# A change to a kernel

A Trainium2 kernel in raw Bass. Each change is traced through the code before it is run; then its result is given, and at the end why.

## The inputs

From the reference program:

~~~python
D_MODEL = 2048
BATCH = 1
SEQ = 256
DEPTH = 1
CHUNK = 64
MEM_LEN = 256
MIX = D_MODEL
EPS = 1e-6
NEG = -1e30
MLA_HEADS = 6
MLA_NOPE = 128
MLA_ROPE = 64
MLA_V = 128
MLA_Q_RANK = 512
MLA_KV_RANK = 256
ROPE_THETA = 10000.0
Q_BLOCK = 128
SSM_INNER = 768
SSM_HEAD_DIM = 64
SSM_HEADS = SSM_INNER // SSM_HEAD_DIM
SSM_GROUPS = 2
SSM_STATE = 128
SSM_CONV = 4
SSM_CONV_DIM = SSM_INNER + 2 * SSM_GROUPS * SSM_STATE
SWA_HEADS = 8
SWA_KV_HEADS = 2
SWA_HEAD_DIM = 64
SWA_WINDOW = 128
SWA_WINDOW_CHUNKS = SWA_WINDOW // CHUNK
X_HEADS = 4
X_HEAD_DIM = 128
D_FF = 5632
FFN_CONV = 3
MLA_COLS = MLA_Q_RANK + MLA_KV_RANK + MLA_ROPE
SSM_COLS = SSM_INNER + SSM_CONV_DIM + SSM_HEADS
SWA_COLS = (SWA_HEADS + 2 * SWA_KV_HEADS) * SWA_HEAD_DIM
IN_COLS = MLA_COLS + SSM_COLS + SWA_COLS
OUT_COLS = MLA_HEADS * MLA_V + SSM_INNER + SWA_HEADS * SWA_HEAD_DIM
kernel_name = "hybrid_mla_ssd_swa_stream_encoder"
~~~

The reference program's inputs, by name, type and shape:

~~~text
x: float32 [1, 256, 2048]
mem: float32 [1, 256, 2048]
positions: int32 [1, 256]
norm_mix: float32 [1, 2048]
w_in: float32 [1, 2048, 3660]
mla_q_norm: float32 [1, 512]
mla_w_uq: float32 [1, 512, 1152]
mla_kv_norm: float32 [1, 256]
mla_w_ukv: float32 [1, 256, 1536]
mla_out_norm: float32 [1, 768]
ssm_conv_w: float32 [1, 4, 1280]
ssm_conv_b: float32 [1, 1280]
ssm_dt_bias: float32 [1, 12]
ssm_a_log: float32 [1, 12]
ssm_d: float32 [1, 12]
ssm_norm: float32 [1, 768]
swa_sinks: float32 [1, 8]
swa_out_norm: float32 [1, 512]
w_out: float32 [1, 2048, 2048]
norm_cross: float32 [1, 2048]
norm_mem: float32 [1, 2048]
cross_wq: float32 [1, 2048, 512]
cross_wkv: float32 [1, 2048, 1024]
cross_wo: float32 [1, 512, 2048]
norm_ffn: float32 [1, 2048]
ffn_w_up: float32 [1, 2048, 11264]
ffn_conv_w: float32 [1, 3, 11264]
ffn_conv_b: float32 [1, 11264]
ffn_w_down: float32 [1, 5632, 2048]
norm_final: float32 [2048]
~~~

## The kernel

This version passes the check below. Parts that the changes do not touch are left out, as marked.

~~~python
from contextlib import ExitStack
import numpy as np
import concourse.bass as bass
from concourse import mybir
F32, F32R, I32 = mybir.dt.float32, mybir.dt.float32r, mybir.dt.int32
ALU, ACT, AX = mybir.AluOpType, mybir.ActivationFunctionType, mybir.AxisListType
P = 128
T = 256
TT = T // P
D = 2048
KD = D // P
M = 256
EPS = 1e-6
NEG = -1e30
FF = 5632
FT = FF // P
RING = 3
CH = 2048
MLA_H, NOPE, ROPE, VD = 6, 128, 64, 128
SSM_H = 12
SWA_H, SWA_D = 8, 64
X_H, X_D = 4, 128
COL_KR, COL_Z, COL_XBC, COL_DT, COL_Q = 768, 832, 1600, 2880, 2892
N_XK, N_XV, N_CQ, N_KRDT, N_XBC, N_QKV, N_ZA, N_U, N_ZB, N_OUT, N_WQ, N_WO, N_FFN = 0, 4, 8, 14, 15, 25, 31, 34, 38, 41, 57, 61, 65
GROUP = 12
GROUPS = FT // 4
V_MIX, V_CROSS, V_FFN, V_CQ, V_CKV, V_MLA, V_SSM, V_SWA, V_CB = 0, 16, 32, 48, 52, 54, 60, 66, 70
V_ROWS_A = 80
V_CW = V_ROWS_A
V_FW = V_CW + 40
# ... lines 31 to 33 left out
C_ID, C_ONE, C_MLA, C_SWA, C_CAUSAL, C_INV, C_SGN = 0, 128, 256, 640, 1024, 1408, 1409
C_ALL = 1410
A_MLA, A_X = SWA_H, SWA_H + MLA_H
# ... lines 37 to 42 left out
        for t, (lo, nk) in enumerate(((0, P), (P, T))):
# ... lines 44 to 56 left out
def products(n):
    extra = {N_U: 3, N_U + 1: 3, N_U + 2: 6, N_U + 3: 1}
    return n + 1 + sum(v for m, v in extra.items() if m <= n)
class Signal:
    def __init__(self, sem):
        self.sem, self.n = sem, 0
class Engine:
    def __init__(self, eng):
        self.eng, self.last = eng, None
    def mark(self, ins, signal):
        ins.then_inc(signal.sem, 1)
        signal.n = signal.n + 1
        self.last = signal
    def settle(self):
        self.eng.wait_ge(self.last.sem, self.last.n)
def encoder(nc, x, mem, positions, norm_mix, w_in, mla_q_norm, mla_w_uq, mla_kv_norm, mla_w_ukv, mla_out_norm,
# ... lines 73 to 76 left out
    with ctx:
# ... lines 78 to 80 left out
        def S(name):
            if name not in signals:
                signals[name] = Signal(ctx.enter_context(nc.semaphore(name)))
            return signals[name]
        raw = sb("raw", [P, RING, CH])
        hi = sb("hi", [P, RING, CH], F32R)
        lo = sb("lo", [P, RING, CH], F32R)
        uh = sb("uh", [P, KD, T], F32R)
        ul = sb("ul", [P, KD, T], F32R)
        ch = sb("ch", [P, 6, T], F32R)
        cl = sb("cl", [P, 6, T], F32R)
        tab = sb("tab", [P, C_ALL])
        vecs = sb("vecs", [P, V_ALL])
        small = sb("small", [P, 112])
        arena = sb("arena", [P, 20400])
        bank = [ctx.enter_context(nc.psum_tensor(f"bank{i}", [P, 512], F32)) for i in range(8)]
        ident, ones = tab[:, C_ID:C_ID + P], tab[:, C_ONE:C_ONE + P]
# ... lines 98 to 112 left out
        convraw, convacc = at(4096, RING, T), at(4864, RING, T)
# ... lines 114 to 134 left out
        mems, xs, junk = at(2560, TT, D), at(6656, TT, D), at(10752, D)
# ... lines 136 to 139 left out
        junk_v = at(15104, D)
        mem_diag, x_diag = at(17152, TT, P), at(17408, TT, P)
        mem_scale = at(17664, T)
        hres = at(2048 + 14000, TT, D)
        hwork = at(6144, TT, D)
        hjunk = at(2048, 4, 512)
# ... lines 146 to 148 left out
        gfin = at(13568, D)
        hf_diag, hf_scale = at(12800, TT, P), at(15616, T)
        s_ss, s_var, s_std, s_r, s_t = 0, 2, 4, 6, 8
        s_dcol, s_sink, s_nsink = 10, 16, 24
        s_cols = 32
        s_dall = 96
        stat = sb("stat", [P, 2, 8])
        pick = sb("pick", [SSM_H, SSM_H], F32R)
        acum_h = sb("acum_h", [SSM_H, T], F32R)
        acum_l = sb("acum_l", [SSM_H, T], F32R)
        mem_r = sb("mem_r", [P, TT])
        mixed = sb("mixed", [P, 4, 6])
# ... lines 161 to 166 stand in the diff
            def raw_free(n):
                sp.wait_ge(S("lo_ready").sem, n - RING + 1)
            def load(n, src, shape, slot=None, off=0):
                slot = n % RING if slot is None else slot
                size = int(np.prod(shape))
                dst = raw[:, slot, off:off + size]
                if len(shape) == 2:
                    dst = dst.rearrange("p (a b) -> p a b", b=shape[1])
                    sp.dma_start(dst, src).then_inc(S(f"raw_landed{slot}").sem, 16)
                else:
                    dst = dst.rearrange("p (a b c) -> p a b c", b=shape[1], c=shape[2])
                    sp.dma_start(dst, src).then_inc(S(f"raw_landed{slot}").sem, 16)
            def rows(w):
                return w[0].rearrange("(k p) c -> p k c", p=P)
            for q in range(4):
                sp.dma_start(mems[:, :, q * 512:(q + 1) * 512],
                             mem[0].rearrange("(t p) d -> p t d", p=P)[:, :, q * 512:(q + 1) * 512]).then_inc(S(f"mem_landed{q}").sem, 16)
                if q % 2:
                    half = q // 2
                    sp.dma_start(raw[:, 0, half * CH // 2:(half + 1) * CH // 2].rearrange("p (a b) -> p a b", b=P),
                                 rows(cross_wkv)[:, half * KD // 2:(half + 1) * KD // 2, 0:P]).then_inc(
                                     S("raw_landed0" if half else "first_landed").sem, 16)
            for q in range(4):
                sp.wait_ge(S(f"mem_landed{q}").sem, 16)
# ... lines 191 to 195 left out
            sp.dma_start(tab[:, 2 * P:], table[:, 2 * P:]).then_inc(vectors, 16)
            at_row = 0
            for v, n in ((norm_mix, 16), (norm_cross, 16), (norm_ffn, 16), (mla_q_norm, 4),
                         (mla_kv_norm, 2), (mla_out_norm, 6), (ssm_norm, 6), (swa_out_norm, 4), (ssm_conv_b, 10)):
                sp.dma_start(vrows[at_row:at_row + n, 0, :], v.rearrange("l (r c) -> (l r) c", c=P)).then_inc(vectors, 16)
                at_row += n
            sp.dma_start(vrows[0:40, 1, :], ssm_conv_w[0].rearrange("k (r c) -> (k r) c", c=P)).then_inc(vectors, 16)
            for k in range(3):
                sp.dma_start(vrows[0:2 * FT, 2 + k, :], ffn_conv_w[0, k].rearrange("(r c) -> r c", c=P)).then_inc(vectors, 16)
            sp.dma_start(vrows[0:2 * FT, 5, :], ffn_conv_b[0].rearrange("(r c) -> r c", c=P)).then_inc(vectors, 16)
            for t in range(TT):
                sp.dma_start(xs[:, t, :], x[0, t * P:(t + 1) * P, :]).then_inc(S("x_landed").sem, 16)
            sp.dma_start(posi.bitcast(I32), positions[0].partition_broadcast(P)).then_inc(S("pos_landed").sem, 16)
            sp.dma_start(small[:, s_dall:s_dall + SSM_H], ssm_d[0].partition_broadcast(P)).then_inc(S("params_landed").sem, 16)
            sp.dma_start(small[:, s_sink:s_sink + SWA_H], swa_sinks[0].partition_broadcast(P)).then_inc(S("params_landed").sem, 16)
            sp.dma_start(row12[:, 0:1], ssm_dt_bias.rearrange("l h -> h l")).then_inc(S("params_landed").sem, 16)
            sp.dma_start(row12[:, 1:2], ssm_a_log.rearrange("l h -> h l")).then_inc(S("params_landed").sem, 16)
# ... lines 213 to 215 left out
            def load_columns(first, count, w, col):
                v = rows(w)
                with sp.Fori(0, count // RING) as i:
                    for s in range(RING):
                        n = first + s
                        sp.wait_ge(S("lo_ready").sem, i * RING + (n - RING + 1))
                        load(n, v[:, :, bass.ds(i * (RING * P) + (col + s * P), P)], (KD, P))
                for s in range(count // RING * RING, count):
                    raw_free(first + s)
                    load(first + s, v[:, :, col + s * P:col + (s + 1) * P], (KD, P))
            load_columns(N_CQ, 6, w_in, 0)
            raw_free(N_KRDT)
            slot = raw[:, N_KRDT % RING, :].rearrange("p (k c) -> p k c", c=P)
            for lo_, hi_, col in ((0, ROPE, COL_KR), (ROPE, ROPE + SSM_H, COL_DT)):
                sp.dma_start(slot[:, :, lo_:hi_], rows(w_in)[:, :, col:col + hi_ - lo_]).then_inc(
                    S(f"raw_landed{N_KRDT % RING}").sem, 16)
# ... lines 232 to 236 left out
            def load4(n, parts):
                raw_free(n)
                off = 0
                for src, k, h, e in parts:
                    dst = raw[:, n % RING, off:off + k * h * e].rearrange("p (k h e) -> p k h e", h=h, e=e)
                    for kt in range(k):
                        sp.dma_start(dst[:, kt], src[:, kt]).then_inc(S(f"raw_landed{n % RING}").sem, 16)
# ... lines 244 to 249 left out
            for m, (g, cb) in enumerate(OUT_CHUNKS):
                raw_free(N_OUT + m)
                load(N_OUT + m, rows(w_out)[:, 4 * g:4 * g + 4, cb * 512:(cb + 1) * 512], (4, 512))
                if m == 2:
                    sp.wait_ge(S("out_done").sem, A_X)
                    for t in range(TT):
                        sp.dma_start(hres[:, t, :], x[0, t * P:(t + 1) * P, :]).then_inc(S("residual_landed").sem, 16)
# ... lines 257 to 260 left out
                raw_free(N_WO + cb)
                load(N_WO + cb, rows(cross_wo)[:, :, cb * 512:(cb + 1) * 512], (4, 512))
            sp.wait_ge(S("mix_added").sem, 24)
            sp.dma_start(gfin[:, :], norm_final.partition_broadcast(P)).then_inc(S("gfin_landed").sem, 16)
            with sp.Fori(0, GROUPS) as i:
                for c in range(GROUP):
                    n = N_FFN + c
                    sp.wait_ge(S("lo_ready").sem, i * GROUP + (n - RING + 1))
                    if c < 8:
                        col = (c % 2) * FF + (c // 2) * P
                        load(n, rows(ffn_w_up)[:, :, bass.ds(i * (4 * P) + col, P)], (KD, P))
# ... lines 272 to 283 stand in the diff
        def _(act):
            a = Engine(act)
            def split(n, i=None, per=GROUP):
                act.wait_ge(S(f"raw_landed{n % RING}").sem, landed_at(n, i, per))
                if i is not None or n >= RING:
# ... lines 289 to 294 stand in the diff
            def block_squares(name, added, cb, first):
                for t in range(TT):
                    act.wait_ge(S(added).sem, first + t)
                    if cb >= 2:
                        a.settle()
                    a.mark(act.activation(hjunk[:, (TT * cb + t) % 4, :], hres[:, t, cb * 512:(cb + 1) * 512], ACT.Square,
                                          accum_out=parts[:, t, cb:cb + 1]), S(f"{name}_parts"))
            def mixed_root(name, c0, c1):
                act.wait_ge(S(f"{name}_var").sem, 1)
                a.mark(act.activation(mixed[:, 1, c0:c1], mixed[:, 0, c0:c1], ACT.Sqrt), S(f"{name}_std"))
            def mixer_hi(name, src, n, dst_h, g_col):
                a.settle()
                for k in range(n):
                    a.mark(act.activation(dst_h[:, k, :], src[:, k, :], ACT.Copy,
                                          scale=vecs[:, g_col + k:g_col + k + 1]), S(f"{name}_hi"))
            def token_hi(name, g, g_col, b):
                act.wait_ge(S(f"{name}_turned").sem, g + 1)
                for k in (2 * g, 2 * g + 1):
                    a.mark(act.activation(uh[:, k, :], bank[b][:, (k % 2) * T:(k % 2 + 1) * T], ACT.Copy,
                                          scale=vecs[:, g_col + k:g_col + k + 1]), S(f"{name}_hi"))
            def squares(name, src, sq, n):
                a.settle()
                a.mark(act.activation(sq[:, 0:n * T], src.rearrange("p a b -> p (a b)"), ACT.Square), S(f"{name}_sq"))
            def root(name, tmp):
                act.wait_ge(S(f"{name}_var").sem, 1)
                a.mark(act.activation(tmp[:, 1, :], tmp[:, 0, :], ACT.Sqrt), S(f"{name}_std"))
            def feature_hi(name, src, n, dst_h, g_col):
                act.wait_ge(S(f"{name}_scaled").sem, 1)
                for k in range(n):
                    a.mark(act.activation(dst_h[:, k, :], src[:, k, :], ACT.Copy,
                                          scale=vecs[:, g_col + k:g_col + k + 1]), S(f"{name}_hi"))
            def attend_exp(j):
                act.wait_ge(S("negmax_ready").sem, j + 1)
                st = stat[:, j % 2, :]
                if j < A_MLA:
                    for t in range(TT):
                        act.activation(st[:, 4 + t:5 + t], small[:, s_sink + j:s_sink + j + 1], ACT.Exp, bias=st[:, t:t + 1])
                for t in range(TT):
                    c0, c1 = span(j, t)
                    ins = act.activation(ssb[:, j % 2, c0:c1], ssb[:, j % 2, c0:c1], ACT.Exp,
                                         bias=st[:, t:t + 1], accum_out=st[:, 2 + t:3 + t])
                a.mark(ins, S("exp_done"))
            def attend_turned(j):
# ... lines 338 to 341 left out
                a.mark(act.copy(pts[:, j % 2, 0:w], bank[5 + j % 2][:, 0:w]), S("probsT_copied"))
            def attend_out(pair):
                act.wait_ge(S("out_done").sem, 2 * pair + 2)
                if pair < A_MLA // 2:
                    ins = act.copy(o_swa[:, pair, :], bank[7][:, 0:T])
                elif pair < A_X // 2:
                    k = 2 * pair - A_MLA
                    ins = act.copy(o_mla[:, k:k + 2, :], bank[7][:, :].rearrange("p (a b) -> p a b", b=T))
                else:
                    k = 2 * pair - A_X
                    ins = act.copy(ch[:, k:k + 2, :], bank[7][:, :].rearrange("p (a b) -> p a b", b=T))
                a.mark(ins, S("out_copied"))
            def wait_product(n):
                act.wait_ge(S("products_done").sem, products(n))
            def take(n, b, dst):
                wait_product(n)
                a.mark(act.copy(dst, bank[b][:, 0:T]), S("tile_taken"))
# ... lines 359 to 386 left out
            for n in range(N_XV, N_XV + 4):
                if n > N_XV:
                    for g in (2 * (n - N_XV) - 2, 2 * (n - N_XV) - 1):
                        act.wait_ge(S("products_done").sem, products(n - 1))
# ... lines 391 to 410 left out
            def conv_first(n):
                c = n - N_XBC
                wait_product(n)
                if c >= RING:
                    act.wait_ge(S("xbc_ready").sem, c - RING + 1)
                a.mark(act.activation(convacc[:, n % RING, :], bank[n % 3][:, 0:T], ACT.Identity,
                                      scale=vecs[:, V_CW + 30 + c:V_CW + 31 + c], bias=vecs[:, V_CB + c:V_CB + c + 1]), S("conv_first"))
# ... lines 418 to 472 left out
            def take_u(n):
                first = products(n - 1)
# ... lines 475 to 477 left out
                for m, dst in enumerate(dsts):
                    act.wait_ge(S("products_done").sem, first + m + 1)
# ... lines 480 to 502 left out
            act.wait_ge(S("products_done").sem, products(N_OUT - 1))
            mixer_hi("mla", o_mla, 6, uh[:, 10:16, :], V_MLA)
            for n in range(N_OUT + 1, N_OUT + 16):
                cb, step_ = (n - N_OUT - 4) // 3, (n - N_OUT - 4) % 3
                if n == N_OUT + 4:
                    act.wait_ge(S("products_done").sem, products(n - 1))
# ... lines 509 to 517 left out
                if cb >= 1 and step_ == 0:
                    block_squares("hx", "mix_added", cb - 1, 9 + 4 * cb - 2)
# ... lines 520 to 523 left out
            block_squares("hx", "mix_added", 3, 23)
            for g in (6, 7):
                token_hi("hx", g, V_CROSS, hx_bank(g))
            token_root("hx")
# ... lines 528 to 543 left out
            for n in range(N_WO, N_WO + 4):
# ... lines 545 to 549 left out
                if cb >= 1:
                    block_squares("hf", "cross_added", cb - 1, TT * cb - 1)
            for g in (4, 5):
                token_hi("hf", g, V_FFN, g)
            block_squares("hf", "cross_added", 3, 7)
            for g in (6, 7):
                token_hi("hf", g, V_FFN, g)
            token_root("hf")
            def ffn_group(i, last=False):
                def at_turn(v, per):
                    return i * per + v
                def gated_hi(k):
                    act.wait_ge(S("prod_ready").sem, at_turn(k + 1 + 4, 4))
                    a.mark(act.copy(ch[:, k, :], prod[:, :]), S("gated_hi"))
                def first_tap(c):
                    s, v, k = c % 4, c % 2, c // 2
                    act.wait_ge(S("fconv_raw").sem, at_turn(c + 3, 8))
                    act.wait_ge(S("prod_ready").sem, at_turn(k + 3, 4))
                    tile = at_turn(v * FT + k, 4)
                    a.mark(act.activation(cacc[:, s, :], craw[:, s, :], ACT.Identity,
                                          scale=vecs[:, bass.ds(tile + (V_FW + 2 * 2 * FT), 1)],
                                          bias=vecs[:, bass.ds(tile + V_FB, 1)]), S("fconv_first"))
                    if v == 1:
                        act.wait_ge(S("fconv_done").sem, at_turn(2 * k + 1, 8))
                        a.mark(act.activation(sil[:, :], cacc[:, s - 1, :], ACT.Silu), S("silu_ready"))
                    elif k > 0:
                        gated_hi(k - 1)
                for c in range(GROUP):
# ... lines 578 to 597 stand in the diff
            step = S("vector_step")
            def go(ins, signal=None):
                d.mark(ins, signal or step)
                d.settle()
            def split(n, i=None, per=GROUP):
                v = n + 1
                dve.wait_ge(S("hi_ready").sem, v if i is None else i * per + v)
                if i is not None or n >= RING:
                    before = products(n - RING)
# ... lines 607 to 612 stand in the diff
                go(dve.tensor_scalar(t, t, -0.5, 1.5, ALU.mult, ALU.add))
                go(dve.tensor_tensor(r, r, t, ALU.mult), last)
            def token_rsqrt(name, last=None):
                v, sd = small[:, s_var:s_var + 2], small[:, s_std:s_std + 2]
                r, t_ = small[:, s_r:s_r + 2], small[:, s_t:s_t + 2]
                go(dve.tensor_scalar(v, small[:, s_ss:s_ss + 2], 1.0 / D, EPS, ALU.mult, ALU.add), S(f"{name}_var"))
                dve.wait_ge(S(f"{name}_std").sem, 1)
                go(dve.reciprocal(r, sd))
                newton(r, v, t_, last)
            def tile_squares(name, src):
                go(dve.tensor_tensor_reduce(junk_v, src[:, 1, :], src[:, 1, :], 1.0, 0.0, ALU.mult, ALU.add,
                                            small[:, s_ss + 1:s_ss + 2]))
                dve.wait_ge(S(f"{name}_ss").sem, 1)
            def sum_parts(name):
                dve.wait_ge(S(f"{name}_parts").sem, 8)
                go(dve.tensor_reduce(small[:, s_ss:s_ss + 2], parts[:, :, :], AX.X, ALU.add))
            def diagonal(name, diag):
                for t in range(TT):
                    d.mark(dve.tensor_scalar(diag[:, t, :], ident, small[:, s_r + t:s_r + t + 1], None, ALU.mult), S(f"{name}_diagonal"))
            def token_lo(name, g, g_col, b):
                dve.wait_ge(S(f"{name}_hi").sem, 2 * g + 2)
                for k in (2 * g, 2 * g + 1):
                    d.mark(dve.scalar_tensor_tensor(out=ul[:, k, :], in0=bank[b][:, (k % 2) * T:(k % 2 + 1) * T],
                                                    scalar=vecs[:, g_col + k:g_col + k + 1], in1=uh[:, k, :].bitcast(F32),
                                                    op0=ALU.mult, op1=ALU.subtract), S(f"{name}_lo"))
            def feature_var(name, b, tmp, dim):
                dve.wait_ge(S(f"{name}_ss").sem, 1)
                go(dve.tensor_scalar(tmp[:, 0, :], bank[b][:, 0:T], 1.0 / dim, EPS, ALU.mult, ALU.add), S(f"{name}_var"))
            def feature_scale(name, src, n, tmp):
                dve.wait_ge(S(f"{name}_std").sem, 1)
                go(dve.reciprocal(tmp[:, 1, :], tmp[:, 1, :]))
                newton(tmp[:, 1, :], tmp[:, 0, :], tmp[:, 2, :])
                go(dve.tensor_tensor(src, src, tmp[:, 1, :].unsqueeze(1).to_broadcast([P, n, T]), ALU.mult), S(f"{name}_scaled"))
            def feature_lo(name, src, n, dst_h, dst_l, g_col):
                dve.wait_ge(S(f"{name}_hi").sem, n)
                for k in range(n):
                    d.mark(dve.scalar_tensor_tensor(out=dst_l[:, k, :], in0=src[:, k, :], scalar=vecs[:, g_col + k:g_col + k + 1],
                                                    in1=dst_h[:, k, :].bitcast(F32), op0=ALU.mult, op1=ALU.subtract), S(f"{name}_lo"))
            def attend_mask(j):
# ... lines 652 to 656 left out
                if j < A_X:
                    col, scale = (C_SWA, SWA_D ** -0.5) if j < A_MLA else (C_MLA, (NOPE + ROPE) ** -0.5)
                    go(dve.scalar_tensor_tensor(out=s[:, 0:w], in0=b[:, 0:w], scalar=scale, in1=tab[:, col:col + w],
                                                op0=ALU.mult, op1=ALU.add), S("scores_taken"))
                else:
                    for t in range(TT):
                        ins = dve.tensor_scalar(s[:, t * T:(t + 1) * T], b[:, t * T:(t + 1) * T], small[:, s_t + t:s_t + t + 1], None, ALU.mult)
                        d.mark(ins, S("scores_taken") if t == 1 else step)
                    d.settle()
                for t in range(TT):
                    c0, c1 = span(j, t)
                    ins = dve.tensor_reduce(st[:, t:t + 1], s[:, c0:c1], AX.X, ALU.max, negate=True)
                    d.mark(ins, S("negmax_ready") if j >= A_MLA and t == 1 else step)
                if j < A_MLA:
                    d.settle()
                    d.mark(dve.tensor_scalar(st[:, 0:2], st[:, 0:2], small[:, s_nsink + j:s_nsink + j + 1], None, ALU.min), S("negmax_ready"))
# ... lines 673 to 690 left out
            dve.wait_ge(S("hi_ready").sem, 1)
# ... lines 692 to 704 left out
            def take_key(n):
                dve.wait_ge(S("products_done").sem, products(n))
# ... lines 707 to 739 left out
            for n in range(N_XV, N_XV + 4):
                if n > N_XV:
                    for g in (2 * (n - N_XV) - 2, 2 * (n - N_XV) - 1):
                        dve.wait_ge(S("products_done").sem, products(n - 1))
# ... lines 744 to 748 left out
            dve.wait_ge(S("products_done").sem, products(N_XV + 3))
# ... lines 750 to 854 left out
            def take_vm(t):
                dve.wait_ge(S("products_done").sem, products(N_U + 2) + t + 1)
# ... lines 857 to 888 left out
            def mixed_rsqrt(name, groups):
# ... lines 890 to 895 left out
                v, sd, r_, t_ = (mixed[:, k, groups[0][0]:groups[-1][0] + 2] for k in range(4))
                go(dve.reciprocal(r_, sd))
                newton(r_, v, t_)
            def add_mixed(n, pair, cb, c):
                dve.wait_ge(S("products_done").sem, products(n))
# ... lines 901 to 934 left out
            def add_bank(b, t, cb, signal):
                d.mark(dve.tensor_tensor(hres[:, t, cb * 512:(cb + 1) * 512], hres[:, t, cb * 512:(cb + 1) * 512], bank[b][:, :],
                                         ALU.add), signal)
# ... lines 938 to 942 left out
            sum_parts("hx")
            token_rsqrt("hx")
            go(dve.tensor_scalar(small[:, s_t:s_t + 2], small[:, s_r:s_r + 2], X_D ** -0.5, None, ALU.mult))
# ... lines 946 to 953 left out
            def cross_lo(k):
                dve.wait_ge(S("out_copied").sem, A_X // 2 + k + 1)
                d.mark(dve.tensor_tensor(cl[:, 2 * k:2 * k + 2, :], bank[7][:, :].rearrange("p (a b) -> p a b", b=T),
                                         ch[:, 2 * k:2 * k + 2, :].bitcast(F32), ALU.subtract), S("cross_lo"))
# ... lines 958 to 963 left out
            for n in range(N_WO, N_WO + 4):
# ... lines 965 to 969 left out
                dve.wait_ge(S("products_done").sem, products(n))
                for t in range(TT):
                    add_bank(2 * cb + t, t, cb, S("cross_added"))
            for g in range(4, 8):
                token_lo("hf", g, V_FFN, g)
            sum_parts("hf")
            token_rsqrt("hf")
            diagonal("hf", hf_diag)
            split(N_FFN + 2)
# ... lines 979 to 982 left out
            def ffn_group(i, first=False, last=False):
                def at_turn(v, per):
                    return i * per + v
                def filter_rest(c):
                    s, v, k = c % 4, c % 2, c // 2
                    dve.wait_ge(S("fconv_first").sem, at_turn(c + 1, 8))
                    d.settle()
                    for tap in (1, 2):
                        col = at_turn(v * FT + k + (V_FW + (2 - tap) * 2 * FT), 4)
                        go(dve.scalar_tensor_tensor(out=cacc[:, s, tap:T], in0=craw[:, s, 0:T - tap], scalar=vecs[:, bass.ds(col, 1)],
                                                    in1=cacc[:, s, tap:T], op0=ALU.mult, op1=ALU.add),
                           S("fconv_done") if tap == 2 else None)
                    if v == 1:
                        dve.wait_ge(S("silu_ready").sem, at_turn(k + 1, 4))
                        go(dve.tensor_tensor(prod[:, :], sil[:, :], cacc[:, s, :], ALU.mult), S("prod_ready"))
                for c in range(GROUP):
                    n = N_FFN + c
                    if c == 8:
                        filter_rest(7)
# ... lines 1002 to 1024 stand in the diff
            per = {S("lo_ready"): GROUP, S("fconv_done"): 8, S("prod_ready"): 4, S("gated_lo"): 4, S("ffn_added"): 8,
                   S("fconv_raw"): 8, step: 8}
            start = {s: s.n for s in per}
            start[S("prod_ready")], start[S("fconv_raw")] = 4, 2
            for s in per:
                s.n = start[s]
            ffn_group(0, first=True)
            start[S("lo_ready")] -= 1
            with dve.Fori(1, GROUPS - 1) as i:
                for s in per:
                    s.n = i * per[s] + start[s]
                ffn_group(i)
            for s in per:
# ... lines 1038 to 1048 stand in the diff
            def ready(n, i=None, per=0):
                pe.wait_ge(S("lo_ready").sem, n + 1 if i is None else i * per + n + 1)
            def three(dst, wh, wl, xh, xl, start, stop, stationary_x=False):
                if stationary_x:
                    pe.matmul(dst, xh, wh, start=start, stop=False)
                    pe.matmul(dst, xh, wl, start=False, stop=False)
                    return pe.matmul(dst, xl, wh, start=False, stop=stop)
                pe.matmul(dst, wh, xh, start=start, stop=False)
                pe.matmul(dst, wh, xl, start=False, stop=False)
                return pe.matmul(dst, wl, xh, start=False, stop=stop)
            def tile_product(n, b, cols=P, mid=None, lo_signal=None, ks=(0, KD)):
                s = n % RING
                for k in range(*ks):
# ... lines 1062 to 1065 left out
                    last = three(bank[b][0:cols, 0:T], hi[:, s, k * P:k * P + cols], lo[:, s, k * P:k * P + cols],
                                 uh[:, k, :], ul[:, k, :], k == 0, k == KD - 1)
                if ks[1] == KD:
                    last.then_inc(done, 1)
            def row_product(n, xh, xl, k0, b0, start, stop, signal=True, ks=range(4), mid=None):
                s = n % RING
                for t in range(TT):
                    if t == 1 and mid:
                        mid()
                    for k in ks:
                        last = three(bank[b0 + t][:, :], hi[:, s, k * 512:(k + 1) * 512], lo[:, s, k * 512:(k + 1) * 512],
                                     xh[:, k0 + k, t * P:(t + 1) * P], xl[:, k0 + k, t * P:(t + 1) * P],
                                     start and k == ks[0], stop and k == ks[-1], stationary_x=True)
                if signal:
# ... lines 1080 to 1086 left out
            def turn_block(name, added, cb, count, bank_of):
                pe.wait_ge(S(added).sem, count)
                for g in (2 * cb, 2 * cb + 1):
                    for k in (2 * g, 2 * g + 1):
                        for t in range(TT):
                            o = (k % 2) * T + t * P
                            last = pe.transpose(bank[bank_of(g)][:, o:o + P], hres[:, t, k * P:(k + 1) * P], ident)
# ... lines 1094 to 1101 left out
            def spread_scale(name, diag, b):
                pe.wait_ge(S(f"{name}_diagonal").sem, TT)
                for t in range(TT):
                    last = pe.matmul(bank[b][:, t * P:(t + 1) * P], ones, diag[:, t, :], start=True, stop=True)
                last.then_inc(S(f"{name}_spread").sem, 1)
            def token_sums(name, sq, n, col):
                for t in range(TT):
                    for k in range(n):
                        last = pe.matmul(bank[0][:, col + t:col + t + 1], sq[:, k * T + t * P:k * T + (t + 1) * P], ones[:, 0:1],
# ... lines 1111 to 1275 left out
            def latent_values(t, s):
                for b, c0, c1 in ((3 + 2 * t, 0, 512), (4 + 2 * t, 512, 768)):
                    for k in range(2):
                        o = k * MLA_H * VD
                        last = three(bank[b][:, 0:c1 - c0], hi[:, s, o + c0:o + c1], lo[:, s, o + c0:o + c1],
                                     ch[:, 4 + k, t * P:(t + 1) * P], cl[:, 4 + k, t * P:(t + 1) * P], k == 0, k == 1,
                                     stationary_x=True)
# ... lines 1283 to 1356 left out
            for cb in range(4):
                n = N_OUT + cb
                ready(n)
# ... lines 1360 to 1362 left out
                row_product(n, ch, cl, 0, 2 * ((cb + 1) % 4), True, True, mid=mids[cb])
            for cb in range(4):
                n = N_OUT + 4 + 3 * cb
                mla_b, ssm_b = 2 * ((2 * cb + 1) % 4), 2 * ((2 * cb + 2) % 4)
                ready(n)
# ... lines 1368 to 1370 left out
                row_product(n, uh, ul, 10, mla_b, True, False)
                if cb > 0:
                    turn_block("hx", "mix_added", cb - 1, 8 + 4 * cb, hx_bank)
                ready(n + 1)
                row_product(n + 1, uh, ul, 14, mla_b, False, True, signal=False, ks=(0, 1))
# ... lines 1376 to 1380 left out
                row_product(n + 1, ch, cl, -2, ssm_b, True, False, ks=(2, 3))
                ready(n + 2)
                row_product(n + 2, ch, cl, 2, ssm_b, False, True)
            ready(N_WQ)
            pe.wait_ge(S("hx_lo").sem, 12)
            tile_product(N_WQ, WQ_BANKS[0], ks=(0, 12))
            turn_block("hx", "mix_added", 3, 24, hx_bank)
            ready(N_WQ + 1)
            tile_product(N_WQ + 1, WQ_BANKS[1], ks=(0, 12))
            pe.wait_ge(S("hx_lo").sem, 16)
            tile_product(N_WQ, WQ_BANKS[0], ks=(12, 16))
            tile_product(N_WQ + 1, WQ_BANKS[1], ks=(12, 16))
            for n in (N_WQ + 2, N_WQ + 3):
                ready(n)
# ... lines 1395 to 1405 left out
            ready(N_WO)
            row_product(N_WO, ch, cl, 0, 0, True, False, signal=False, ks=range(2))
            both(turn_probs, A_X // 2 + 1)
            ready(N_WO + 1)
            row_product(N_WO + 1, ch, cl, 0, 2, True, False, signal=False, ks=range(2))
            both(head_out, A_X // 2 + 1)
            pe.wait_ge(S("cross_lo").sem, 2)
            for cb in (0, 1):
                row_product(N_WO + cb, ch, cl, 0, 2 * cb, False, True, ks=range(2, 4))
            def turn_hf(cb):
                turn_block("hf", "cross_added", cb, TT * cb + TT, lambda g: g)
            for cb in (2, 3):
# ... lines 1418 to 1424 stand in the diff
                        ready(N_FFN)
                        pe.wait_ge(S("hf_lo").sem, 8)
                        tile_product(N_FFN, 0, ks=(0, 8))
                        turn_hf(3)
                        pe.wait_ge(S("hf_lo").sem, 12)
                        tile_product(N_FFN, 0, ks=(8, 12))
                        ready(N_FFN + 1)
                        tile_product(N_FFN + 1, 1, ks=(0, 12))
                        pe.wait_ge(S("hf_lo").sem, 16)
                        tile_product(N_FFN, 0, ks=(12, KD))
                        spread_scale("hf", hf_diag, 3)
                        tile_product(N_FFN + 1, 1, ks=(12, KD))
                    if first and c < 2:
                        continue
# ... lines 1439 to 1444 stand in the diff
                    row_product(N_FFN + c, ch, cl, 0, FFN_BANKS[c - 8], True, False, signal=False, ks=range(3))
                pe.wait_ge(S("gated_lo").sem, i * 4 + 4)
                for c in (8, 9):
                    row_product(N_FFN + c, ch, cl, 0, FFN_BANKS[c - 8], False, True, ks=range(3, 4))
                for c in (10, 11):
                    ready(N_FFN + c, i, GROUP)
                    if c == 11:
# ... lines 1452 to 1462 stand in the diff
TAKEN_XBC = 7
TAKEN_U = TAKEN_XBC + 16 + 3
N_SSD = 27
N_PAIR = 33
def z_bank(n):
    return n % 3 if n < N_U else (n - N_ZB + 1) % 3
def hx_bank(g):
    return (4, 5, 0, 1)[g % 4]
def pair_of(n):
    if N_PAIR <= n < N_PAIR + A_MLA // 2:
# ... lines 1473 to 1487 left out
def kernel(**inputs):
# ... lines 1489 to 1500 left out
    args.append(nc.dram_tensor("out_0_dram", (1, T, D), F32, kind="ExternalOutput").ap())
# ... lines 1502 to 1504 left out
~~~

## The check

Each version is built for the chip and then run in the instruction-level simulator with its race detector on. The run must end, and the outputs must be finite and agree with the reference within bounds. A version can fail by a data race, a semaphore race, a deadlock, NaN or inf, wrong values, a read of memory that it has not written, or a refusal by the build. The simulator fills memory that was never written with NaN and refuses most reads of bytes that still belong to an earlier tile. The race detector takes semaphore waits and drains, with what follows from them, as order. Queue order serves between TensorE's matmuls and transposes, except in the row-tile case below; on another engine it does not order a compute instruction's write after an earlier compute instruction's read, whatever the distance. It also counts as data races, when nothing orders them, two engines on one PSUM bank and 32-partition quadrant, reads included; two matmuls from different row tiles of one tiling mode into one bank and quadrant; and two Pool instructions in which different Q7 cores both read or both write the same 16 partitions, the cores being counted from each operand's start partition. A wait on an engine's compute instruction covers its earlier compute instructions. Most reads of SBUF or PSUM bytes last written under another tensor's name are refused, padding included.

## Change 1, to the kernel above

~~~diff
--- before.py
+++ after.py
@@ -161,6 +161,8 @@
         parts = sb("parts", [P, TT, 4])
         row12 = sb("row12", [SSM_H, 4])
         assert arena.shape[1] >= 18176 + 768 + 256
+        last_hi = uh[:, 0:8, :].rearrange("p a b -> p (a b)")
+        last_lo_ = uh[:, 8:16, :].rearrange("p a b -> p (a b)")
         block = ctx.enter_context(nc.Block())
         @block.sync
         def _(sp):
@@ -272,12 +274,15 @@
                     else:
                         cb = c - 8
                         load(n, rows(ffn_w_down)[:, bass.ds(i * 4, 4), cb * 512:(cb + 1) * 512], (4, 512))
-            for cb in range(4):
-                for t in range(TT):
-                    sp.wait_ge(S(f"out_ready{t}").sem, cb + 1)
-                    sp.dma_start(out[0, t * P:(t + 1) * P, cb * 512:(cb + 1) * 512],
-                                 hwork[:, t, cb * 512:(cb + 1) * 512]).then_inc(S("out_stored").sem, 16)
-            sp.wait_ge(S("out_stored").sem, 16 * TT * 4)
+            for t in range(TT):
+                for half in range(2):
+                    if t == 1 and half == 1:
+                        sp.wait_ge(S("out_ready_act").sem, 2)
+                    else:
+                        sp.wait_ge(S(f"out_ready{t}").sem, 2 * half + 2)
+                    cols = slice(half * 1024, (half + 1) * 1024)
+                    sp.dma_start(out[0, t * P:(t + 1) * P, cols], hwork[:, t, cols]).then_inc(S("out_stored").sem, 16)
+            sp.wait_ge(S("out_stored").sem, 16 * TT * 2)
         def landed_at(n, i, per):
             return landed(n) if i is None else i * (16 * per // RING) + landed(n)
         @block.scalar
@@ -289,6 +294,18 @@
                     before = products(n - RING)
                     act.wait_ge(S("products_done").sem, before if i is None else i * per + before)
                 a.mark(act.copy(hi[:, n % RING, :], raw[:, n % RING, :]), S("hi_ready"))
+            def last_split(n, i):
+                act.wait_ge(S(f"raw_landed{n % RING}").sem, landed_at(n, i, GROUP))
+                act.wait_ge(S("products_done").sem, i * GROUP + products(N_FFN + 7))
+                a.mark(act.copy(last_hi, raw[:, n % RING, :]), S("hi_ready"))
+            def last_squares(t, cb):
+                act.wait_ge(S("last_added").sem, 4 * t + cb + 1)
+                a.settle()
+                a.mark(act.activation(hjunk[:, (4 * t + cb) % 4, :], hres[:, t, cb * 512:(cb + 1) * 512], ACT.Square,
+                                      accum_out=parts[:, t, cb:cb + 1]), S(f"final_parts{t}"))
+            def last_root(t):
+                act.wait_ge(S(f"final_var{t}").sem, 1)
+                a.mark(act.activation(small[:, s_std + t:s_std + t + 1], small[:, s_var + t:s_var + t + 1], ACT.Sqrt), S(f"final_std{t}"))
             def token_root(name):
                 act.wait_ge(S(f"{name}_var").sem, 1)
                 a.mark(act.activation(small[:, s_std:s_std + 2], small[:, s_var:s_var + 2], ACT.Sqrt), S(f"{name}_std"))
@@ -578,20 +595,24 @@
                     if c == 8:
                         first_tap(7)
                         gated_hi(3)
-                    if not (last and c >= GROUP - 2):
+                    if last and c == GROUP - 3:
+                        last_split(N_FFN + GROUP - 1, i)
+                    elif not (last and c >= GROUP - 2):
                         split(N_FFN + c + 2, i, GROUP)
                     if 0 < c < 8:
                         first_tap(c - 1)
             with act.Fori(0, GROUPS - 1) as i:
                 ffn_group(i)
             ffn_group(GROUPS - 1, True)
-            for cb in range(4):
-                block_squares("final", "ffn_added", cb, 8 * (GROUPS - 1) + TT * cb + 1)
-            token_root("final")
-            act.wait_ge(S("final_r").sem, 1)
-            for cb in range(4):
+            a.mark(act.activation(small[:, 110:111], ones[:, 0:1], ACT.Sqrt), S("root_loaded"))
+            for t in range(TT):
+                for cb in range(4):
+                    last_squares(t, cb)
+                last_root(t)
+            act.wait_ge(S("final_r1").sem, 1)
+            for cb in (2, 3):
                 c = slice(cb * 512, (cb + 1) * 512)
-                a.mark(act.activation(hwork[:, 0, c], hwork[:, 0, c], ACT.Copy, scale=small[:, s_r:s_r + 1]), S("out_ready0"))
+                a.mark(act.activation(hwork[:, 1, c], hwork[:, 1, c], ACT.Copy, scale=small[:, s_r + 1:s_r + 2]), S("out_ready_act"))
         @block.vector
         def _(dve):
             d = Engine(dve)
@@ -607,6 +628,10 @@
                     dve.wait_ge(S("products_done").sem, before if i is None else i * per + before)
                 d.mark(dve.tensor_tensor(lo[:, n % RING, :], raw[:, n % RING, :], hi[:, n % RING, :].bitcast(F32), ALU.subtract),
                        S("lo_ready"))
+            def last_lo(n, i):
+                dve.wait_ge(S("hi_ready").sem, i * GROUP + n + 1)
+                dve.wait_ge(S("products_done").sem, i * GROUP + products(N_FFN + 7))
+                d.mark(dve.tensor_tensor(last_lo_, raw[:, n % RING, :], last_hi.bitcast(F32), ALU.subtract), S("lo_ready"))
             def newton(r, v, t, last=None):
                 go(dve.tensor_tensor(t, r, r, ALU.mult))
                 go(dve.tensor_tensor(t, t, v, ALU.mult))
@@ -1002,23 +1027,20 @@
                         gated_lo(3, at_turn)
                     if c in (3, 5, 7):
                         gated_lo((c - 3) // 2, at_turn)
-                    if not (last and c >= GROUP - 2) and not (first and c == 0):
+                    if last and c == GROUP - 3:
+                        last_lo(n + 2, i)
+                    elif not (last and c >= GROUP - 2) and not (first and c == 0):
                         split(n + 2, i, GROUP)
                     if c < 8:
                         dve.wait_ge(S("products_done").sem, at_turn(products(n), GROUP))
                         d.mark(dve.tensor_tensor(craw[:, c % 4, :], bank[c % 2][:, 0:T], hf_scale, ALU.mult), S("fconv_raw"))
                     if 0 < c < 8:
                         filter_rest(c - 1)
-                    if c >= 9:
+                    if c >= 9 and not last:
                         for cb in ((c - 9,) if c < 11 else (2, 3)):
                             dve.wait_ge(S("products_done").sem, at_turn(products(N_FFN + 8 + cb), GROUP))
                             for t in range(TT):
                                 add_bank(FFN_BANKS[cb] + t, t, cb, S("ffn_added"))
-                            if last:
-                                d.settle()
-                                for t in range(TT):
-                                    cols = slice(cb * 512, (cb + 1) * 512)
-                                    d.mark(dve.tensor_tensor(hwork[:, t, cols], hres[:, t, cols], gfin[:, cols], ALU.mult), step)
             def gated_lo(k, at_turn):
                 dve.wait_ge(S("gated_hi").sem, at_turn(k + 1, 4))
                 d.mark(dve.tensor_tensor(cl[:, k, :], prod[:, :], ch[:, k, :].bitcast(F32), ALU.subtract), S("gated_lo"))
@@ -1038,11 +1060,30 @@
                 s.n = start[s] + per[s] * (GROUPS - 1)
             dve.wait_ge(S("gfin_landed").sem, 16)
             ffn_group(GROUPS - 1, last=True)
-            sum_parts("final")
-            token_rsqrt("final", S("final_r"))
-            for cb in range(4):
-                c = slice(cb * 512, (cb + 1) * 512)
-                d.mark(dve.tensor_scalar(hwork[:, 1, c], hwork[:, 1, c], small[:, s_r + 1:s_r + 2], None, ALU.mult), S("out_ready1"))
+            def last_rsqrt(t):
+                ss, v, sd, r, t_ = (small[:, s + t:s + t + 1] for s in (s_ss, s_var, s_std, s_r, s_t))
+                dve.wait_ge(S(f"final_parts{t}").sem, 4)
+                go(dve.tensor_reduce(ss, parts[:, t, :], AX.X, ALU.add))
+                go(dve.tensor_scalar(v, ss, 1.0 / D, EPS, ALU.mult, ALU.add), S(f"final_var{t}"))
+                dve.wait_ge(S(f"final_std{t}").sem, 1)
+                go(dve.reciprocal(r, sd))
+                newton(r, v, t_, S(f"final_r{t}"))
+            def last_scale(t, cbs):
+                for cb in cbs:
+                    c = slice(cb * 512, (cb + 1) * 512)
+                    d.mark(dve.tensor_scalar(hwork[:, t, c], hwork[:, t, c], small[:, s_r + t:s_r + t + 1], None, ALU.mult), S(f"out_ready{t}"))
+            for t in range(TT):
+                for cb in range(4):
+                    dve.wait_ge(S("last_done").sem, 4 * t + cb + 1)
+                    cols = slice(cb * 512, (cb + 1) * 512)
+                    add_bank(LAST_BANKS[t][cb], t, cb, S("last_added"))
+                    d.settle()
+                    d.mark(dve.tensor_tensor(hwork[:, t, cols], hres[:, t, cols], gfin[:, cols], ALU.mult), step)
+                    if (t, cb) == (1, 0):
+                        last_rsqrt(0)
+                        last_scale(0, range(4))
+            last_rsqrt(1)
+            last_scale(1, (0, 1))
         @block.tensor
         def _(pe):
             done = S("products_done").sem
@@ -1418,7 +1459,19 @@
                 ready(N_WO + cb)
                 row_product(N_WO + cb, ch, cl, 0, 2 * cb, True, True, mid=lambda: turn_hf(cb - 2))
             turn_hf(2)
-            def ffn_group(i, first=False):
+            def last_blocks(i, t, cb, ks, signal):
+                n = N_FFN + 8 + cb
+                s = n % RING
+                if t == 0:
+                    ready(n, i, GROUP)
+                for k in ks:
+                    cols = slice(k * 512, (k + 1) * 512)
+                    wh, wl = (last_hi[:, cols], last_lo_[:, cols]) if cb == 3 else (hi[:, s, cols], lo[:, s, cols])
+                    last_ = three(bank[LAST_BANKS[t][cb]][:, :], wh, wl, ch[:, k, t * P:(t + 1) * P], cl[:, k, t * P:(t + 1) * P],
+                                  k == 0, k == 3, stationary_x=True)
+                if signal:
+                    last_.then_inc(S("last_done").sem, 1)
+            def ffn_group(i, first=False, last=False):
                 for c in range(8):
                     n = N_FFN + c
                     if first and c == 0:
@@ -1439,6 +1492,17 @@
                     ready(n, i, GROUP)
                     pe.wait_ge(S("fconv_raw").sem, i * 8 + (c + 1))
                     tile_product(n, c % 2)
+                if last:
+                    pe.wait_ge(S("gated_lo").sem, i * 4 + 3)
+                    for cb in range(3):
+                        last_blocks(i, 0, cb, range(3), False)
+                    pe.wait_ge(S("gated_lo").sem, i * 4 + 4)
+                    for cb in range(3):
+                        last_blocks(i, 0, cb, range(3, 4), True)
+                    last_blocks(i, 0, 3, range(4), True)
+                    for cb in range(4):
+                        last_blocks(i, 1, cb, range(4), True)
+                    return
                 for c in (8, 9):
                     pe.wait_ge(S("gated_lo").sem, i * 4 + 3)
                     ready(N_FFN + c, i, GROUP)
@@ -1452,11 +1516,13 @@
                         pe.wait_ge(S("ffn_added").sem, i * 8 + 2)
                     row_product(N_FFN + c, ch, cl, 0, FFN_BANKS[c - 8], True, True)
             ffn_group(0, True)
-            with pe.Fori(1, GROUPS) as i:
+            with pe.Fori(1, GROUPS - 1) as i:
                 ffn_group(i)
+            ffn_group(GROUPS - 1, last=True)
 KEY_BANKS = (0, 1, 2, 7)
 X_BANKS = (1, 3, 6, 7, 0, 1, 3, 6)
 FFN_BANKS = (2, 4, 6, 2)
+LAST_BANKS = ((2, 3, 4, 5), (6, 7, 0, 1))
 WQ_BANKS = (2, 7, 0, 1)
 OUT_CHUNKS = [(3, cb) for cb in range(4)] + [(g, cb) for cb in range(4) for g in range(3)]
 N_VECTORS = 16 * (1 + 9 + 1 + 3 + 1)
~~~

### Trace

1. The hunks in order.
 - Two F32R views of `uh`, `last_hi` (rows 0-7) and `last_lo_` (rows 8-15).
 - SP output: four stores of 1024 columns, final wait 64.
 - ACT helpers `last_split`, `last_squares`, `last_root`.
 - ACT tail: c == 9 calls `last_split`; a warming Sqrt writes `small[:, 110:111]`; squares and root run per token tile; ACT scales half of tile 1.
 - DVE `last_lo`.
 - DVE last group: c == 9 calls `last_lo`; no bank adds there.
 - DVE tail: per-tile adds, rsqrt and scaling.
 - PE `last_blocks`, with a last group outside the loop and `Fori(1, GROUPS - 1)`.
 - `LAST_BANKS`.

2. Shapes of the views. `uh[:, 0:8, :]` is 8 × 256 = 2048 columns, equal to `CH`, so `act.copy(last_hi, raw[:, n % RING, :])` matches. Element types are those of `hi` and `lo`. The bytes are written and read under the name `uh`. PE takes 512-column slices, one bank each.

3. Is `uh` free when overwritten? `last_split` waits on `i * GROUP + products(N_FFN + 7)` with i = 10. products(72) = 73 + 13 = 86, so the value is 206. Groups 0-9 each give 12 increments: eight tiles, then four row products, since c = 8 and 9 pass `signal=False` once. Group 10 gives eight, from 198 to 206. The count is reached exactly at the last tile product, the final PE read of `uh`/`ul`. `last_lo` has the same wait for rows 8-15. The earlier DVE reads of `uh` in `token_lo` precede `hf_lo`, which PE awaited. Both writes are ordered.

4. Ring slots. 73 % 3 = 1, 74 % 3 = 2, 75 % 3 = 0, 76 % 3 = 1. Tile 76 would reuse slot 1 of `hi`/`lo`, still holding 73. It goes to `uh` instead, and `cb == 3` selects those views. `raw` slot 1 is refilled after `lo_ready` reaches 120 + 74 = 194, meaning tile 73 is split. Slot 0 for 75 waits on products(72), slot 2 for 74 on products(71), both reached. `last_lo` asks `hi_ready` for 120 + 77 = 197, ACT's 77th position in that turn. PE's `ready(76, 10, GROUP)` asks `lo_ready` for 197, given by `last_lo`. Tile counts agree.

5. Could the last group block? PE finishes tiles 65-72, then waits on `gated_lo` 43, then `ready` for 73, 74, 75. DVE splits 75 at c == 8, after `filter_rest(7)` and `gated_lo(3)`, which need only products to 72 and ACT's `first_tap(7)` and `gated_hi(3)`. None of these awaits a row product. Tile 76 needs its load, freed by the split of 73 at c == 6. No cycle arises.

6. PSUM banks. Tile 0 takes 2, 3, 4, 5 and tile 1 takes 6, 7, 0, 1. Is a bank still being read by DVE? Group 9's adds precede group 10's gated_lo instructions on DVE, and a wait on an engine's compute instruction covers its earlier compute instructions, so `gated_lo` ≥ 43 covers banks 2-7. Banks 0 and 1 are read into `craw`. At c == 7 `gated_lo(2)` comes before that c's `craw` read, so 43 would not cover bank 1. But banks 0 and 1 are first written for t = 1, cb 2 and 3, after `gated_lo` ≥ 44, and `gated_lo(3)` follows the c == 7 read. DVE reads a new bank only after its own `last_done` count, and PE never returns to it. Different banks do not collide, as the Trainium skill's PSUM page states.

7. Accumulation. Each bank holds one group: start at k == 0, stop at k == 3. For cb 0-2 of tile 0 the k = 3 part comes later, in the same bank with no other start. The PSUM page's clearing of a zero region therefore touches no foreign group. `last_done` increments come as cb 0, 1, 2, 3 for tile 0, then tile 1, matching `4 * t + cb + 1`.

8. Operands `ch` and `cl`: ks 0-2 follow count 43, k = 3 follows 44, and `gated_lo` followed `gated_hi`. Ordered.

9. DVE tail. `add_bank` marks `last_added` and `d.settle()` waits before `hres` is read into `hwork`. The `hwork` writes are marked `step` without settling. Does `last_scale` read them too early? Between them lies `last_rsqrt`, whose `go` calls wait on later DVE marks, covering them. `step` has its true number restored after the loop, and `last_added` starts at zero outside any loop.

10. ACT tail. ACT's Python counts for marks inside its Fori lag the hardware. Does `a.settle()` then use a weak number? The mark on `root_loaded` comes first, with n = 1 and a fresh semaphore, so the first settle is exact and covers everything earlier. Later settles use `final_parts0`, `final_std0` and `final_parts1`, all unrolled. `hjunk[(4t + cb) % 4]` is rewritten on tile 1 after those settles; any FFN buffer beneath it had its DVE reads before `last_added`.

11. Column 110 of `small` lies inside 112 and past `s_dall + 12` = 108; the input is `ones`, a table column used throughout. No printed line reads it.

12. Cross-engine order of statistics. DVE waits `final_parts0` ≥ 4; ACT made those after `last_added` 4. DVE marks `final_var0`, ACT takes the root, DVE waits `final_std0`. This runs after iteration (1, 0), needing `last_done` 5; PE awaits none of it, so it ends. Columns s + t are disjoint for t = 0 and 1. Old reads of `parts` precede `last_added` on DVE; `s_std` readers precede `final_var`.

13. Final scaling. DVE scales tile 0, columns 0-2047 (`out_ready0` 1-4), and tile 1, columns 0-1023 (`out_ready1` 1-2). ACT scales tile 1, columns 1024-2047, after `final_r1`, whose instruction follows all tile-1 `hwork` products. Stores wait 2, 4, 2 and `out_ready_act` 2; four × 16 = 64. Every output column is scaled once.

14. Removed waits: `ffn_added` of the last group had as users the old final squares, DVE's own `d.settle()` before the old `hwork` products, and the c == 11 wait, bypassed by `return`. `gfin_landed` stays ahead of the group.

15. The riskiest access is the overwrite of `uh` by tile 76, closed by the wait at 206; next is bank 1's reuse, closed by `gated_lo` 44. No fault follows from the printed lines, so a clean run is expected; hidden definitions leave a small remainder.

Verdict before the run: it passes the check (chance of passing: 88 in 100).

### Result

The version passed the check. It also gave the right result on a Trainium2 chip.

## Why change 1 passed

A near version failed with a semaphore race:

~~~text
SemaphoreRace: SP (I-419) waits for semaphore $119 out_ready1 >= 2, which can be met by DVE (I-3288) (incremented it to 1), DVE (I-3289) (incremented it to 2) and also by Activation (I-1517) (incremented it to 3), Activation (I-1518) (incremented it to 4): on hardware the wait may pass after either.
~~~

From that version to this one:

~~~diff
--- before.py
+++ after.py
@@ -277,5 +277,8 @@
             for t in range(TT):
                 for half in range(2):
-                    sp.wait_ge(S(f"out_ready{t}").sem, 2 * half + 2)
+                    if t == 1 and half == 1:
+                        sp.wait_ge(S("out_ready_act").sem, 2)
+                    else:
+                        sp.wait_ge(S(f"out_ready{t}").sem, 2 * half + 2)
                     cols = slice(half * 1024, (half + 1) * 1024)
                     sp.dma_start(out[0, t * P:(t + 1) * P, cols], hwork[:, t, cols]).then_inc(S("out_stored").sem, 16)
@@ -608,7 +611,7 @@
                 last_root(t)
             act.wait_ge(S("final_r1").sem, 1)
-            for cb in (1, 3):
+            for cb in (2, 3):
                 c = slice(cb * 512, (cb + 1) * 512)
-                a.mark(act.activation(hwork[:, 1, c], hwork[:, 1, c], ACT.Copy, scale=small[:, s_r + 1:s_r + 2]), S("out_ready1"))
+                a.mark(act.activation(hwork[:, 1, c], hwork[:, 1, c], ACT.Copy, scale=small[:, s_r + 1:s_r + 2]), S("out_ready_act"))
         @block.vector
         def _(dve):
@@ -1081,5 +1084,5 @@
                         last_scale(0, range(4))
             last_rsqrt(1)
-            last_scale(1, (0, 2))
+            last_scale(1, (0, 1))
         @block.tensor
         def _(pe):
~~~

The place most easily broken is the last tile's handoff to SP, where two engines scale one tile's halves. DVE marks `out_ready1` twice through `last_scale(1, (0, 1))`, covering columns 0-1023. ACT marks `S("out_ready_act")` twice for `cb in (2, 3)`, columns 1024-2047. SP's third store waits for `out_ready1` ≥ 2 and its fourth takes `sp.wait_ge(S("out_ready_act").sem, 2)`. Each semaphore thus has one incrementing engine, and each store waits for the engine that wrote its columns.

In the near version both engines incremented `out_ready1`, DVE for blocks 0 and 2, ACT for 1 and 3. Blocks 0 and 1 formed the first half, so the value 2 could come from DVE's blocks 0 and 2 while block 1 was unscaled. The message names that wait, `out_ready1 >= 2`, with DVE I-3288, I-3289 and Activation I-1517, I-1518 as possible sources. The rule comes from the message: a wait that either engine's increments can meet does not show which engine has finished.

The other real risks also close: `i * GROUP + products(N_FFN + 7)` = 206 protects `uh`, and `gated_lo` ≥ 44 protects bank 1.

The trace in hindsight. Step 13 decided the point on which the near version failed: `out_ready0` reaches 4, `out_ready1` 2 and `out_ready_act` 2, and the stores' sum is 4 × 16 = 64. It counted them without asking whether one wait could be met by two engines, so step 15 ranked the `uh` overwrite riskiest instead. The recounts agree: 86, 198 to 206, `lo_ready` 194 and 197, `gated_lo` 43 and 44. Step 10's remark on FFN buffers under `hjunk` rested on layouts left out; the passing run settles it for the detector.

To carry over. When a change splits one output's final scaling between two engines, check that each store's wait is on a semaphore only one engine increments, or whose uncounted increments are ordered after the wait or after the counted ones, and that the engine whose increments are counted wrote exactly the stored columns.
